# State-space mixer block with memory cross-attention and a feed-forward stage

A Trainium2 kernel in Tile, and a series of changes to it. Each change is traced through the code, then its result is given.

`trunk` runs a mixer (`MixerIn` and the S5 branch), cross-attention to a memory (`Memory` and `stage_b`) and a feed-forward stage (`stage_c`). A `tab` tile of 512 columns holds 2 × `NJ` values, so `T` is 2048 and the mixer works through `NB` = 4 blocks of 512 rows. Projections split each fp32 operand into a high and a low F32R half and add three matmuls in PSUM; ScalarE and VectorE evacuate the results, and GpSimd helps to combine them. Generators in `k.fg` and `k.bg` are interleaved with the projections: `k.step` gives turns only to the first entry of each list, which fixes the order in which instructions are recorded. The framework derives all semaphores from the recorded reads and writes of each tile, and the pools `raw` (4 slots), `t` (58) and `ps` (8) are shared across the stages.

## The inputs

The reference program's inputs, by name, type and shape:

~~~text
x: float32 [1, 2048, 1024]
mem: float32 [1, 256, 1024]
mix_norm_w: float32 [1, 1024]
w_in: float32 [1, 1024, 2828]
s5_lambda_re: float32 [1, 16, 64]
s5_lambda_im: float32 [1, 16, 64]
s5_log_dt: float32 [1, 16]
s5_b_re: float32 [1, 16, 64, 16]
s5_b_im: float32 [1, 16, 64, 16]
s5_c_re: float32 [1, 16, 16, 64]
s5_c_im: float32 [1, 16, 16, 64]
s5_d: float32 [1, 256]
s5_w_glu: float32 [1, 256, 256]
ssd_conv_w: float32 [1, 4, 1792]
ssd_conv_b: float32 [1, 1792]
ssd_dt_bias: float32 [1, 12]
ssd_a_log: float32 [1, 12]
ssd_d: float32 [1, 12]
ssd_norm_w: float32 [1, 768]
w_out: float32 [1, 1024, 1024]
xa_norm_w: float32 [1, 1024]
mem_norm_w: float32 [1, 1024]
xa_wq: float32 [1, 1024, 1024]
xa_wk: float32 [1, 1024, 1024]
xa_wv: float32 [1, 1024, 1024]
xa_wo: float32 [1, 1024, 1024]
ffn_norm_w: float32 [1, 1024]
ffn_w_up: float32 [1, 1024, 5632]
ffn_conv_w: float32 [1, 3, 2816]
ffn_conv_b: float32 [1, 2816]
ffn_w_down: float32 [1, 2816, 1024]
final_norm_w: float32 [1024]
~~~

## The kernel

This version passes the check below. Parts that the changes do not touch are left out, as marked.

~~~python
from contextlib import ExitStack
import numpy as np
import concourse.bass as bass
import concourse.tile as tile
from concourse import mybir
from concourse.masks import make_identity
F32 = mybir.dt.float32
F32R = mybir.dt.float32r
I32 = mybir.dt.int32
AF = mybir.ActivationFunctionType
ALU = mybir.AluOpType
AX = mybir.AxisListType
P = 128
LOG2E = 1.4426950408889634
ROUND = 12582912.0
def flat(a):
    return a.rearrange("p a b -> p (a b)")
def bcol(a, n):
    return a.rearrange("p (a b) -> p a b", b=1).to_broadcast([a.shape[0], a.shape[1], n])
class Kit:
    def __init__(self, tc, cx, n_t, n_raw):
        self.tc, self.nc = tc, tc.nc
        self.V, self.S, self.G, self.TE = tc.nc.vector, tc.nc.scalar, tc.nc.gpsimd, tc.nc.tensor
        ep = cx.enter_context
        self.cp = ep(tc.tile_pool(name="const", bufs=1))
        self.dp = ep(tc.tile_pool(name="dram", bufs=1, space=bass.MemoryType.DRAM))
        self.rp = ep(tc.tile_pool(name="raw", bufs=n_raw))
        self.tp = ep(tc.tile_pool(name="t", bufs=n_t))
        self.pp = ep(tc.tile_pool(name="ps", bufs=8, space=bass.MemoryType.PSUM))
        self.sm = ep(tc.tile_pool(name="small", bufs=4))
        self.fg, self.bg = [], []
        nc = self.nc
        self.ident = self.cp.tile([P, P], F32, name="ident")
        make_identity(nc, self.ident)
        self.m05 = self.cp.tile([P, 1], F32, name="m05")
        nc.vector.memset(self.m05, -0.5)
    def raw(self, n=1024):
        return self.rp.tile([P, n], F32, tag="raw", name="raw")
    def t(self, dt=F32, n=512, p=P):
        return self.tp.tile([p, n], dt, tag="t", name="t")
    def ps(self):
        return self.pp.tile([P, 512], F32, tag="ps", name="ps")
    def step(self, n=1, m=1):
        for lst, k in ((self.fg, n), (self.bg, m)):
            for _ in range(k):
                while lst:
                    try:
                        next(lst[0])
                        break
                    except StopIteration:
                        lst.pop(0)
    def drain(self, bg=False):
        lst = self.bg if bg else self.fg
        while lst:
            try:
                next(lst[0])
            except StopIteration:
                lst.pop(0)
    def halves(self, src, hi, lo):
        self.S.activation(hi, src, AF.Copy)
        self.V.tensor_tensor(lo, src, hi.bitcast(F32), op=ALU.subtract)
    def split(self, src, n=512):
        hi, lo = self.t(F32R, n), self.t(F32R, n)
        self.halves(src, hi, lo)
        return hi, lo
    def split2(self, raw):
        return [self.split(raw[:, 0:512]), self.split(raw[:, 512:1024])]
    def load(self, src):
        raw = self.raw()
        self.nc.sync.dma_start(out=raw, in_=src)
        return raw
    def load2(self, src):
        return self.split2(self.load(src))
    def mm3(self, out, terms, first=True, last=True):
        n = len(terms)
        for i, (lh, ll, rh, rl) in enumerate(terms):
            self.TE.matmul(out, lh, rh, start=first and i == 0, stop=False)
            self.TE.matmul(out, lh, rl, start=False, stop=False)
            self.TE.matmul(out, ll, rh, start=False, stop=last and i == n - 1)
    def rstd(self, out, ss, scale, eps):
        n = out.shape[1]
        self.V.tensor_scalar(out, ss, scale, eps, op0=ALU.mult, op1=ALU.add)
        self.G.tensor_tensor(out, out, self.m05[:, 0:1].to_broadcast([P, n]), op=ALU.pow)
    def norm(self, x, xs, w):
        ss = self.sm.tile([P, 1], F32, tag="ss", name="ss")
        self.S.activation(xs, x, AF.Square, accum_out=ss)
        self.rstd(ss, ss, 1.0 / 1024, 1e-6)
        self.V.scalar_tensor_tensor(xs, x, ss[:, 0:1], w, op0=ALU.mult, op1=ALU.mult)
    def tr4(self, src, hf):
        p = self.ps()
        for q in range(4):
            c = (hf * 4 + q) * 128
            self.TE.transpose(p[:, q * 128:q * 128 + 128], src[:, c:c + 128], self.ident)
        return p
    def exp(self, pool, x, n, tag):
        V = self.V
        def t(nm, dt=F32):
            return pool.tile([P, n], dt, tag=f"{tag}{nm}", name=f"{tag}{nm}")
# ... lines 99 to 113 left out
class MixerIn:
    def __init__(self, k, cx, a, dram, T):
        self.k, self.a, self.d, self.T, self.NB = k, a, dram, T, T // 512
        nc, tc, V, G = k.nc, k.tc, k.V, k.G
        ep = cx.enter_context
        def pool(nm, bufs):
            return ep(tc.tile_pool(name="a" + nm, bufs=bufs, reuse_waits="tile"))
        self.cp, self.up, self.zp, self.sp, self.lp = pool("C", 1), pool("U", 15), pool("Z", 1), pool("S", 2), pool("L", 1)
        cp = self.cp
        c = lambda shape, nm, dt=F32: cp.tile(shape, dt, name=nm)
        self.xw = k.raw()
        G.dma_start(out=self.xw, in_=a["mix_norm_w"].partition_broadcast(P))
        self.cw = c([P, 14, 5], "cw")
        nc.sync.dma_start(out=self.cw, in_=a["ssd_cw"])
        V.tensor_scalar(self.cw, self.cw, 0.5, None, op0=ALU.mult)
        self.dtb = c([12, 1], "dtb")
        nc.sync.dma_start(out=self.dtb, in_=a["ssd_dtb"])
        self.D, self.nw = c([P, 6], "D"), c([P, 6], "nw")
        nc.sync.dma_start(out=self.D, in_=a["ssd_D"])
        nc.sync.dma_start(out=self.nw, in_=a["ssd_nw"])
        V.tensor_scalar(self.nw, self.nw, 0.5, None, op0=ALU.mult)
        al = c([P, 12], "al")
        G.dma_start(out=al, in_=a["ssd_alog"].partition_broadcast(P))
        self.na = c([P, 12], "na")
        V.tensor_scalar(self.na, k.exp(self.sp, al, 12, "ea"), -1.0, None, op0=ALU.mult)
        self.one = c([P, 1], "one")
        V.memset(self.one, 1.0)
        self.tri = c([P, P], "tri")
        V.memset(self.tri, 1.0)
# ... lines 143 to 159 left out
        wdr = c([P, 96], "wdr")
        nc.sync.dma_start(out=wdr, in_=a["w_dt"])
        self.wdh, self.wdl = c([P, 96], "wdh", F32R), c([P, 96], "wdl", F32R)
        k.halves(wdr, self.wdh, self.wdl)
        self.halo = c([P, 14, 3], "halo")
        V.memset(self.halo, 0.0)
        self.pk = [c([P, 4, 44], f"pk{i}") for i in range(2)]
        for q in self.pk:
            V.memset(q, 0.0)
        self.prev = [self.u() for i in range(2)]
        for q in self.prev:
            V.memset(q, 0.0)
    def u(self, n=384, dt=F32):
        return self.up.tile([P, n], dt, tag="u", name="u")
    def norm1(self, t):
        k = self.k
        x = k.load(self.a["x"][t * 128:t * 128 + 128, :])
        xs = k.raw()
        k.norm(x, xs, self.xw)
        return xs
    def norm1_direct(self):
        k = self.k
        hs = [(k.t(F32R), k.t(F32R)) for _ in range(8)]
        for t in range(4):
            xs = self.norm1(t)
            for hf in range(2):
                p = k.tr4(xs, hf)
                for q in range(4):
                    h, l = hs[hf * 4 + q]
                    s, pq = slice(t * 128, t * 128 + 128), p[:, q * 128:q * 128 + 128]
                    k.halves(pq, h[:, s], l[:, s])
        return hs
    def norm1_rest(self):
        k = self.k
        for t in range(4, self.T // 128):
            xs = self.norm1(t)
            yield
            yield
            ht = k.raw()
            for hf in range(2):
                k.S.activation(ht[:, hf * 512:hf * 512 + 512], k.tr4(xs, hf), AF.Copy)
                yield
            b, o = divmod(t * 128, 512)
            k.nc.scalar.dma_start(out=self.d["h1T"][b].rearrange("p (a n) -> p a n", a=8)[:, :, o:o + 128], in_=ht.rearrange("p (a n) -> p a n", a=8))
    def load_h(self, b):
        hs = []
        for c in range(4):
            hs += self.k.load2(self.d["h1T"][b][:, c * 1024:c * 1024 + 1024])
        return hs
    def proj(self, hs, i):
        k = self.k
        w = self.ahead.pop(0)
        self.fetch()
        p = k.ps()
        for part in range(2):
            h, l = w[part]
            k.mm3(p, [(h[:, q * 128:q * 128 + 128], l[:, q * 128:q * 128 + 128], *hs[part * 4 + q]) for q in range(4)], first=part == 0, last=part == 1)
            k.step()
        return p
    def fetch(self):
        if self.order:
            self.ahead.append(self.k.load2(self.a["w_in"][self.order.pop(0)]))
    def conv(self, p, j):
        k, cw = self.k, self.cw
        gb = k.t(n=515)
        k.V.tensor_copy(gb[:, 0:3], self.halo[:, j, :])
        k.S.activation(gb[:, 3:515], p, AF.Copy)
        k.V.tensor_copy(self.halo[:, j, :], gb[:, 512:515])
        xc = k.t()
        k.S.activation(xc, p, AF.Identity, bias=cw[:, j, 4:5], scale=cw[:, j, 3:4])
        for q in (2, 1, 0):
            k.V.scalar_tensor_tensor(xc, gb[:, q:q + 512], cw[:, j, q:q + 1], xc, op0=ALU.mult, op1=ALU.add)
        th = k.t()
        k.S.activation(th, xc, AF.Tanh)
        k.V.scalar_tensor_tensor(xc, th, 1.0, xc, op0=ALU.add, op1=ALU.mult)
        return xc
    def zgate(self, p, i):
        k = self.k
        th = k.t()
        k.S.activation(th, p, AF.Tanh, scale=0.5)
        z = self.zp.tile([P, 512], F32, tag=f"z{i}", name="z")
        k.V.scalar_tensor_tensor(z, th, 1.0, p, op0=ALU.add, op1=ALU.mult)
        return z
    def dtprep(self, hs, b):
        k, V, S, TE = self.k, self.k.V, self.k.S, self.k.TE
        p = k.ps()
        k.mm3(p[0:12, :], [(self.wdh[:, q * 12:q * 12 + 12], self.wdl[:, q * 12:q * 12 + 12], *hs[q]) for q in range(8)])
        df = k.t(p=12)
        S.activation(df, p[0:12, :], AF.Identity, bias=self.dtb[:, 0:1])
        yield
        pt = k.ps()
        for c in range(4):
            TE.transpose(pt[:, c * 12:c * 12 + 12], df[:, c * 128:c * 128 + 128], k.ident[0:12, 0:12])
        sm = lambda nm, dt=F32: self.sp.tile([P, 48], dt, tag=nm, name=nm)
        v, nv = sm("v"), sm("nv")
        V.tensor_copy(v, pt[:, 0:48])
        V.scalar_tensor_tensor(nv, v, -1.0, v, op0=ALU.mult, op1=ALU.min)
        e = k.exp(self.sp, nv, 48, "ed")
        s, s2, q = sm("s"), sm("s2"), sm("q")
        V.tensor_scalar(s, e, 2.0, None, op0=ALU.add)
        V.reciprocal(s, s)
        V.tensor_tensor(s, s, e, op=ALU.mult)
        V.tensor_tensor(s2, s, s, op=ALU.mult)
        V.tensor_scalar(q, s2, 1 / 15., 1 / 13., op0=ALU.mult, op1=ALU.add)
        V.tensor_tensor(q, q, s2, op=ALU.mult)
        for c in (1 / 11., 1 / 9., 1 / 7., 1 / 5., 1 / 3.):
            V.scalar_tensor_tensor(q, q, c, s2, op0=ALU.add, op1=ALU.mult)
        V.scalar_tensor_tensor(q, q, 1.0, s, op0=ALU.add, op1=ALU.mult)
        V.tensor_scalar(v, v, 0.0, None, op0=ALU.max)
        dt, da, acs, hr, nacs, E, cd = sm("dt"), sm("da"), sm("acs"), sm("hr", F32R), sm("nacs"), sm("E"), sm("cd")
        V.scalar_tensor_tensor(dt, q, 2.0, v, op0=ALU.mult, op1=ALU.add)
        r4 = lambda a: a.rearrange("p (a b) -> p a b", b=12)
        V.tensor_tensor(r4(da), r4(dt), self.na.rearrange("p (a b) -> p a b", a=1).to_broadcast([P, 4, 12]), op=ALU.mult)
        yield
        pa = k.ps()
        TE.matmul(pa[:, 0:48], self.tri, da, start=True, stop=True)
        V.tensor_copy(acs, pa[:, 0:48])
        pk = self.pk[b % 2]
        V.tensor_copy(hr, acs)
        V.tensor_copy(pk[:, :, 0:12], r4(hr.bitcast(F32)))
        V.tensor_tensor(pk[:, :, 32:44], r4(acs), r4(hr.bitcast(F32)), op=ALU.subtract)
        yield
        pr = k.ps()
        for c in range(4):
            TE.transpose(pr[0:44, c * 128:c * 128 + 128], pk[:, c, :], k.ident)
        rows = k.t(F32R, p=44)
        S.activation(rows, pr[0:44, :], AF.Copy)
        V.tensor_scalar(nacs, acs, -1.0, None, op0=ALU.mult)
        S.activation(E, acs, AF.Exp)
        pc = k.ps()
        TE.matmul(pc[:, 0:48], self.last, acs, start=True, stop=True)
        S.activation(cd, pc[:, 0:48], AF.Exp)
        self.dd = dict(dt=dt, rows=rows, nacs=nacs, E=E, cd=cd)
        yield
    def ssd(self, b, pr, dd, xs, Bs, Cs, zs, sqacc):
        k, V, S, G, TE = self.k, self.k.V, self.k.S, self.k.G, self.k.TE
        r6 = lambda a: a.rearrange("p (a b) -> p a b", b=64)
        v6 = lambda a, c: bcol(a[:, c * 12 + pr * 6:c * 12 + pr * 6 + 6], 64)
        L = self.lp.tile([P, 4, 6, P], F32, tag="L", name="L")
        for hh in range(6):
            h = pr * 6 + hh
            p = k.ps()
            TE.matmul(p, self.sel[h], dd["rows"], start=True, stop=False)
            TE.matmul(p, self.idr, self.mask, start=False, stop=True)
            for c in range(4):
                S.activation(L[:, c, hh, :], p[:, c * 128:c * 128 + 128], AF.Exp, bias=dd["nacs"][:, c * 12 + h:c * 12 + h + 1])
            yield
        gt = [k.t() for _ in range(3)]
        st = {}
        def stage_in(c):
            cs = slice(c * 128, c * 128 + 128)
            px = k.ps()
            for i in range(3):
                TE.transpose(px[:, i * 128:i * 128 + 128], xs[i][:, cs], k.ident)
            xdt, xdd = self.u(), self.u()
            V.tensor_tensor(r6(xdt), r6(px[:, 0:384]), v6(dd["dt"], c), op=ALU.mult)
            V.tensor_tensor(r6(xdd), r6(xdt), L[:, c, :, 127:128].to_broadcast([P, 6, 64]), op=ALU.mult)
            pB = k.ps()
            for i in range(2):
                TE.transpose(pB[:, i * 128:i * 128 + 128], Bs[i][:, cs], k.ident)
            Bt = self.u(256)
            S.activation(Bt, pB[:, 0:256], AF.Copy)
            st[c] = [xdt, xdd, Bt]
        def stage_cb(c):
            cs = slice(c * 128, c * 128 + 128)
            pc = k.ps()
            for i in range(2):
                TE.matmul(pc[:, i * 128:i * 128 + 128], Bs[i][:, cs], Cs[i][:, cs], start=True, stop=True)
            M = [self.u() for _ in range(2)]
            for i in range(2):
                m3 = M[i].rearrange("p (h l) -> p h l", h=3)
                V.tensor_tensor(m3, L[:, c, i * 3:i * 3 + 3, :], pc[:, i * 128:i * 128 + 128].rearrange("p (h l) -> p h l", h=1).to_broadcast([P, 3, P]), op=ALU.mult)
            st[c].append(M)
        def stage_y(c):
            cs = slice(c * 128, c * 128 + 128)
            xdt, xdd, Bt, M = st[c]
            po = k.ps()
            for i in range(2):
                o = slice(i * 192, i * 192 + 192)
                TE.matmul(po[:, o], Cs[i][:, cs], self.prev[pr][:, o], start=True, stop=True)
            yo = self.u()
            V.tensor_tensor(r6(yo), r6(po[:, 0:384]), v6(dd["E"], c), op=ALU.mult)
            pS = k.ps()
            for i in range(2):
                o = slice(i * 192, i * 192 + 192)
                TE.matmul(pS[:, o], Bt[:, i * 128:i * 128 + 128], xdd[:, o], start=True, stop=True)
            np_ = self.u()
            V.tensor_tensor(r6(np_), r6(self.prev[pr]), v6(dd["cd"], c), op=ALU.mult)
            V.tensor_tensor(np_, pS[:, 0:384], np_, op=ALU.add)
            self.prev[pr] = np_
            pd = k.ps()
            for h in range(6):
                o = slice(h * 64, h * 64 + 64)
                TE.matmul(pd[:, o], M[h // 3][:, (h % 3) * 128:(h % 3) * 128 + 128], xdt[:, o], start=True, stop=True)
            V.tensor_tensor(yo, pd[:, 0:384], yo, op=ALU.add)
            st[c] = yo
        def stage_out(c):
            cs = slice(c * 128, c * 128 + 128)
            yo = st.pop(c)
            py = k.ps()
            for i in range(3):
                TE.transpose(py[:, i * 128:i * 128 + 128], yo[:, i * 128:i * 128 + 128], k.ident)
            for i in range(3):
                j = pr * 3 + i
                V.scalar_tensor_tensor(gt[i][:, cs], xs[i][:, cs], self.D[:, j:j + 1], py[:, i * 128:i * 128 + 128], op0=ALU.mult, op1=ALU.add)
                V.tensor_tensor(gt[i][:, cs], gt[i][:, cs], zs[j][:, cs], op=ALU.mult)
        stage_in(0)
        yield
# ... lines 368 to 380 left out
        for i in range(3):
            j = pr * 3 + i
            if pr == 0 and i == 0:
                S.activation(sqacc, gt[i], AF.Square)
            else:
                sq = k.t()
                S.activation(sq, gt[i], AF.Square)
                V.tensor_tensor(sqacc, sqacc, sq, op=ALU.add)
            S.activation(gt[i], gt[i], AF.Copy, scale=self.nw[:, j:j + 1])
            k.nc.scalar.dma_start(out=self.d["yT"][b * 4:b * 4 + 4, :, 2 + j, :].rearrange("c p n -> p c n"), in_=gt[i].rearrange("p (c n) -> p c n", c=4))
            yield
        if pr == 1:
            for _ in range(4):
                yield
            pq = k.ps()
            for c in range(4):
                TE.matmul(pq[:, c:c + 1], sqacc[:, c * 128:c * 128 + 128], self.one, start=True, stop=True)
            k.rstd(self.d["rs"][:, b * 4:b * 4 + 4], pq[:, 0:4], 0.25 / 768, 1e-6)
            yield
    def run(self, last):
        k = self.k
        one = [0, 1]
        for pr in range(2):
            one += [2 + pr * 3 + i for i in range(3)] + [8 + pr * 3 + i for i in range(3)]
            for i in range(2):
                one += [14 + pr * 2 + i, 18 + pr * 2 + i]
        self.order, self.ahead = one * self.NB, []
        hs = self.norm1_direct()
        self.fetch()
        self.fetch()
        k.bg.insert(0, self.norm1_rest())
        for b in range(self.NB):
            if b:
                hs = self.load_h(b)
            sqacc = self.zp.tile([P, 512], F32, tag="sqa", name="sqa")
            zs = [None] * 6
            dtp = self.dtprep(hs, b)
            next(dtp)
            for i in range(2):
                p = self.proj(hs, i)
                ut = k.t()
                k.S.activation(ut, p, AF.Copy)
                k.nc.scalar.dma_start(out=self.d["u"][i][:, b * 512:b * 512 + 512], in_=ut)
                next(dtp, None)
            for pr in range(2):
                if b == self.NB - 1 and pr == 1:
                    k.bg.append(last)
                for i in range(3):
                    zs[pr * 3 + i] = self.zgate(self.proj(hs, 2 + pr * 3 + i), pr * 3 + i)
                    next(dtp, None)
                xs = [self.conv(self.proj(hs, 8 + pr * 3 + i), pr * 3 + i) for i in range(3)]
                Bs, Cs = [], []
                for i in range(2):
                    Bs.append(self.conv(self.proj(hs, 14 + pr * 2 + i), 6 + pr * 2 + i))
                    Cs.append(self.conv(self.proj(hs, 18 + pr * 2 + i), 10 + pr * 2 + i))
                k.drain()
                k.fg.append(self.ssd(b, pr, self.dd, xs, Bs, Cs, zs, sqacc))
def s5_setup(k, a, d, up, NJ):
    nc, V, G, TE, S = k.nc, k.V, k.G, k.TE, k.S
    sp = d["s5p"]
    sm = lambda nm, dt=F32: sp.tile([P, 16], dt, tag="5" + nm, name=nm)
    def b16(x, n=16):
        return bcol(x, n)
    lr, li, ld = sm("lr"), sm("li"), sm("ld")
    nc.sync.dma_start(out=lr, in_=a["s5_lre"])
    nc.sync.dma_start(out=li, in_=a["s5_lim"])
    G.dma_start(out=ld, in_=a["s5_ldt"].partition_broadcast(P))
    dsk = sp.tile([16, 16], F32, tag="dsk", name="dsk")
    nc.sync.dma_start(out=dsk, in_=a["s5_dT"])
    sgn = sp.tile([P, 1], F32, tag="sgn", name="sgn")
# ... lines 451 to 490 left out
    Xr, Xi, Yr, Yi = (sp.tile([P, 16, 9], F32, tag=n, name=n) for n in ("Xr", "Xi", "Yr", "Yi"))
# ... lines 492 to 495 left out
    tq = sp.tile([P, 16, 4], F32, tag="tq", name="tq")
    def power(o, m, n):
        s, t = o - m, tq[:, :, 0:n]
        br, bi = Xr[:, :, m:m + 1].to_broadcast([P, 16, n]), Xi[:, :, m:m + 1].to_broadcast([P, 16, n])
        ar, ai, xr, xi = Xr[:, :, s:s + n], Xi[:, :, s:s + n], Xr[:, :, o:o + n], Xi[:, :, o:o + n]
        V.tensor_tensor(xr, br, ar, op=ALU.mult)
        V.tensor_tensor(t, bi, ai, op=ALU.mult)
        V.tensor_tensor(xr, xr, t, op=ALU.subtract)
        V.tensor_tensor(xi, br, ai, op=ALU.mult)
        V.tensor_tensor(t, bi, ar, op=ALU.mult)
        V.tensor_tensor(xi, xi, t, op=ALU.add)
# ... lines 507 to 525 left out
    big = lambda nm: sp.tile([P, 16, 16], F32, tag="5" + nm, name=nm)
    b1, b2, Ca, Cb, Ba, Bb = (big(n) for n in ("b1", "b2", "Ca", "Cb", "Ba", "Bb"))
    t2 = up(256).rearrange("p (a b) -> p a b", a=16)
    for t, n in ((b1, "s5_b1"), (b2, "s5_b2"), (Ca, "s5_c1"), (Cb, "s5_c2")):
        nc.sync.dma_start(out=t, in_=a[n])
    V.tensor_scalar(b2, b2, sgn[:, 0:1], None, op0=ALU.mult)
    V.tensor_scalar(Ca, Ca, sgn[:, 0:1], -1.0, op0=ALU.mult, op1=ALU.mult)
# ... lines 533 to 539 left out
    def comb(gs, A, X, B, Y, op):
        def m(v):
            return v[:, gs, :].rearrange("p g (s c) -> p g s c", s=1).to_broadcast([P, 4, 8, 16])
        def n(v):
            return v.rearrange("p g (s c) -> p g s c", c=1).to_broadcast([P, 4, 8, 16])
        o, w = k.t(), k.t()
        o4, w4 = (v.rearrange("p (g s c) -> p g s c", g=4, s=8) for v in (o, w))
        V.tensor_tensor(o4, m(A), n(X), op=ALU.mult)
        V.tensor_tensor(w4, m(B), n(Y), op=ALU.mult)
        V.tensor_tensor(o, o, w, op=op)
        return o
    def put(dst, src):
        G.dma_start(out=dst.rearrange("g p n -> p g n"), in_=src.rearrange("p (g n) -> p g n", g=4))
    for q in range(4):
        gs = slice(q * 4, q * 4 + 4)
        C1 = comb(gs, Ca, Xr[:, gs, 1:9], Cb, Xi[:, gs, 1:9], ALU.add)
        put(d["cct"][gs, :, 0:128], C1)
        yield
        C2 = comb(gs, Cb, Xr[:, gs, 1:9], Ca, Xi[:, gs, 1:9], ALU.subtract)
        put(d["cct"][gs, :, 128:256], C2)
        yield
        p = k.ps()
        for i in range(4):
            g = q * 4 + i
            TE.matmul(p[0:16, i * 128:i * 128 + 16], Ba[:, g, :], Ca[:, g, :], start=True, stop=True)
            TE.matmul(p[0:16, i * 128 + 16:i * 128 + 128], Ba[:, g, :], C1[:, i * 128:i * 128 + 112], start=True, stop=True)
        Ks, td, Tt = k.t(p=16), sp.tile([16, 4, 16], F32, tag="td", name="td"), k.t()
        S.activation(Ks, p[0:16, :], AF.Copy)
        V.tensor_tensor(td, k.ident[0:16, 0:16].rearrange("p (a b) -> p a b", a=1).to_broadcast([16, 4, 16]), bcol(dsk[:, gs], 16), op=ALU.mult)
        k3 = Ks.rearrange("p (g n) -> p g n", g=4)
        V.tensor_tensor(k3[:, :, 0:16], k3[:, :, 0:16], td, op=ALU.add)
        G.memset(Tt, 0.0)
        yield
        t3 = Tt.rearrange("p (g n) -> p g n", g=4)
        for s in range(8):
            nc.sync.dma_start(out=t3[16 * s:16 * s + 16, :, 16 * s:128], in_=k3[:, :, 0:128 - 16 * s])
        yield
        yield
        put(d["cct"][gs, :, 256:384], Tt)
        yield
        for w in range(2):
            if w == 0:
                WT = comb(gs, Ba, Yr[:, gs, 0:8], Bb, Yi[:, gs, 0:8], ALU.add)
            else:
                WT = comb(gs, Ba, Yi[:, gs, 0:8], Bb, Yr[:, gs, 0:8], ALU.subtract)
# ... lines 585 to 589 left out
            S.activation(Ws, p, AF.Copy)
            put(d["ww"][gs, :, w * 128:w * 128 + 128], Ws)
            yield
    r8 = d["r8"]
# ... lines 594 to 597 left out
    Er, Ei = (sp.tile([P, nst + 3, 16], F32, tag=n, name=n) for n in ("Er", "Ei"))
# ... lines 599 to 608 left out
    for gq in range(8):
# ... lines 610 to 614 left out
        for q in range(nst):
            m = 1 << q
            tt = up(256).rearrange("p (g j) -> p g j", g=2)[:, :, 0:m]
            er, ei = bcol(Er[:, 3 + q, gs], m), bcol(Ei[:, 3 + q, gs], m)
            co, so, ci, si = c3[:, :, m:2 * m], s3[:, :, m:2 * m], c3[:, :, 0:m], s3[:, :, 0:m]
            G.tensor_tensor(co, ci, er, op=ALU.mult)
# ... lines 621 to 625 left out
            if q >= 4:
                yield
        for h, v in ((0, c3), (1, s3)):
            G.dma_start(out=d["tab"][gs, :, h, :].rearrange("g p n -> p g n"), in_=v)
        yield
def stage_s5(k, a, d, T):
    nc, V, S, G, TE = k.nc, k.V, k.S, k.G, k.TE
    NJ = T // 8
    JH = NJ // 128
    with ExitStack() as cx:
        bp = cx.enter_context(k.tc.tile_pool(name="s5big", bufs=12, reuse_waits="tile"))
        big = lambda: bp.tile([P, 1024], F32, tag="b", name="b")
        wgr = k.t()
        nc.sync.dma_start(out=wgr, in_=a["w_glu"])
        wgh, wgl = k.split(wgr)
        ut = {}
        for jh in range(JH):
            uf = [big() for _ in range(2)]
            for i in range(2):
                nc.sync.dma_start(out=uf[i], in_=d["u"][i][:, jh * 1024:jh * 1024 + 1024])
            for gh in range(2):
                ut[jh, gh] = big()
# ... lines 648 to 661 left out
        us, vs, kons = {}, {}, {}
        def load(g):
            tab, ww, cct = k.t(), k.t(n=256), k.t(n=384)
            nc.sync.dma_start(out=tab, in_=d["tab"][g].rearrange("p a b -> p (a b)"))
            nc.sync.dma_start(out=ww, in_=d["ww"][g])
            nc.sync.dma_start(out=cct, in_=d["cct"][g])
            kons[g] = (tab, ww, cct)
        def inp(g):
            p = k.ps()
            for jh in range(JH):
                TE.transpose(p[:, jh * 128:jh * 128 + 128], ut[jh, g // 8][:, (g % 8) * 128:(g % 8) * 128 + 128], k.ident)
            us[g] = k.t(n=NJ)
            S.activation(us[g], p[:, 0:NJ], AF.Copy)
# ... lines 675 to 736 left out
        for b in range(T // 512):
            gs = [k.split(gf[i, b]) for i in range(2)]
            for o in range(2):
# ... lines 740 to 743 left out
                V.scalar_tensor_tensor(th, th, 1.0, gf[o, b], op0=ALU.add, op1=ALU.mult)
                G.dma_start(out=d["yT"][b * 4:b * 4 + 4, :, o, :].rearrange("c p n -> p c n"), in_=th.rearrange("p (c n) -> p c n", c=4))
                yield
class Memory:
    def __init__(self, k, a, d):
        self.k, self.a, self.d = k, a, d
    def prep(self):
        k, nc = self.k, self.k.nc
        mw = k.raw()
        k.G.dma_start(out=mw, in_=self.a["mem_norm_w"].partition_broadcast(P))
        self.m = [(k.t(F32R), k.t(F32R)) for _ in range(4)]
        for t in range(2):
            x = k.load(self.a["mem"][t * 128:t * 128 + 128, :])
            xs = k.raw()
            k.norm(x, xs, mw)
            yield
            yield
            for hf in range(2):
                p = k.tr4(xs, hf)
                for q in range(2):
                    h, l = (v.rearrange("p (a m) -> p a m", a=2)[:, :, t * 128:t * 128 + 128] for v in self.m[hf * 2 + q])
                    k.halves(p[:, q * 256:q * 256 + 256].rearrange("p (a m) -> p a m", a=2), h, l)
                yield
    def proj(self, name, n=1):
        k = self.k
        out = [(k.t(F32R), k.t(F32R)) for _ in range(4)]
        for dt in range(8):
            w = k.load2(self.a[name][dt])
            p = k.ps()
            o = p[:, 0:256]
            for part in range(2):
                h, l = w[part]
                terms = []
                for q in range(4):
                    mh, ml = self.m[part * 2 + q // 2]
                    s = slice((q % 2) * 256, (q % 2) * 256 + 256)
                    terms.append((h[:, q * 128:q * 128 + 128], l[:, q * 128:q * 128 + 128], mh[:, s], ml[:, s]))
                k.mm3(o, terms, first=part == 0, last=part == 1)
                k.step(n)
            s = slice((dt % 2) * 256, (dt % 2) * 256 + 256)
            k.halves(o, out[dt // 2][0][:, s], out[dt // 2][1][:, s])
        return out
    def scores(self, K, n=1):
        k = self.k
        for h in range(4):
            W = [k.load2(self.a["wqT"][2 * h + q]) for q in range(2)]
            kh, kl = K[h]
            for f2 in range(4):
                p = k.ps()
                for q in range(2):
                    ft = f2 * 2 + q
                    terms = []
                    for e in range(2):
                        wh, wl = W[e][ft // 4]
                        ws, ks = slice((ft % 4) * 128, (ft % 4) * 128 + 128), slice(e * 256, e * 256 + 256)
                        terms.append((wh[:, ws], wl[:, ws], kh[:, ks], kl[:, ks]))
                    k.mm3(p[:, q * 256:q * 256 + 256], terms)
                go = k.t()
                k.S.activation(go, p, AF.Copy)
                k.nc.scalar.dma_start(out=self.d["G"][f2 * 2:f2 * 2 + 2, :, h * 256:h * 256 + 256].rearrange("a p n -> p a n"), in_=go.rearrange("p (a n) -> p a n", a=2))
                k.step(n)
    def values(self, Vt, n=1):
        k = self.k
        for h in range(4):
            W = [k.load2(self.a["wo"][2 * h + q]) for q in range(2)]
            vh, vl = Vt[h]
            for mt in range(2):
                for nh in range(2):
                    p = k.ps()
                    terms = []
                    for e in range(2):
                        s = slice(e * 256 + mt * 128, e * 256 + mt * 128 + 128)
                        terms.append((vh[:, s], vl[:, s], *W[e][nh]))
                    k.mm3(p, terms)
                    vo = k.t()
                    k.S.activation(vo, p, AF.Copy)
                    k.nc.scalar.dma_start(out=self.d["VW"][2 * h + mt][:, nh * 512:nh * 512 + 512], in_=vo)
                    k.step(n)
def stage_b(k, cx, a, d, T, BT=1024):
    nc, tc, V, S, G = k.nc, k.tc, k.V, k.S, k.G
    NT = T // 128
    ep = cx.enter_context
    bp = ep(tc.tile_pool(name="bB", bufs=9, reuse_waits="tile"))
    t2p = ep(tc.tile_pool(name="bT", bufs=10, reuse_waits="tile"))
    big = lambda: bp.tile([P, 1024], F32, tag="b", name="b")
    r2 = lambda: t2p.tile([P, 512], F32R, tag="t2", name="t2")
    gp = ep(tc.tile_pool(name="bG", bufs=8, reuse_waits="tile"))
    xaw, ffw = big(), big()
    G.dma_start(out=xaw, in_=a["xa_norm_w"].partition_broadcast(P))
    G.dma_start(out=ffw, in_=a["ffn_norm_w"].partition_broadcast(P))
    def loadw(src):
        return [k.load2(src[kt]) for kt in range(8)]
    def evac(src):
        out = []
        for hf in range(2):
            p = k.tr4(src, hf)
            h, l = r2(), r2()
            k.halves(p, h, l)
            out.append((h, l))
        return out
    def proj(act, W, nh, kts):
        p = k.ps()
        terms = []
        for kt in kts:
            h, l = act[kt // 4]
            s = slice((kt % 4) * 128, (kt % 4) * 128 + 128)
            terms.append((h[:, s], l[:, s], *W[kt][nh]))
        k.mm3(p, terms)
        return p
    W = loadw(a["w_out"])
    ys = {}
    def yprep(t):
        raw = k.load(d["yT"][t].rearrange("p a b -> p (a b)"))
        act = []
        for hf in range(2):
            h, l = r2(), r2()
            k.halves(raw[:, hf * 512:hf * 512 + 512], h, l)
            act.append((h, l))
        x = big()
        nc.sync.dma_start(out=x, in_=a["x"][t * 128:t * 128 + 128, :])
        ys[t] = (act, x)
# ... lines 865 to 867 left out
    for t in range(NT):
# ... lines 869 to 878 left out
        if t >= NT - 8:
            kt = t - (NT - 8)
            raw, pair = k.load(d["G"][kt]), []
            for nh in range(2):
                h, l = (gp.tile([P, 512], F32R, tag="g", name="g") if kt >= 6 else k.t(F32R) for _ in range(2))
# ... lines 884 to 887 left out
    def prep(t):
        x, xs = big(), k.raw()
        nc.sync.dma_start(out=x, in_=d["x1"][t * 128:t * 128 + 128, :])
        ss, rs = (k.sm.tile([P, 1], F32, tag=n, name=n) for n in ("sq", "rq"))
        S.activation(xs, x, AF.Square, accum_out=ss)
        k.rstd(rs, ss, 256.0 / 1024, 256.0 * 1e-6)
        V.tensor_tensor(xs, x, xaw, op=ALU.mult)
        st[t] = [x, rs, evac(xs)]
    def scores(t, mid=None):
        x, rs, act = st[t]
        pe = big()
        mx, su = (k.sm.tile([P, 4], F32, tag=n, name=n) for n in ("mx", "su"))
        for nh in range(2):
            if nh and mid:
                mid()
            p = proj(act, Gw, nh, range(8))
            m2, s2 = mx[:, 2 * nh:2 * nh + 2], su[:, 2 * nh:2 * nh + 2]
            V.tensor_reduce(m2, p.rearrange("p (a b) -> p a b", a=2), axis=AX.X, op=ALU.max)
            V.tensor_scalar(m2, m2, rs[:, 0:1], -1.0, op0=ALU.mult, op1=ALU.mult)
            for j in range(2):
                h = 2 * nh + j
                S.activation(pe[:, h * 256:h * 256 + 256], p[:, j * 256:j * 256 + 256], AF.Exp, bias=mx[:, h:h + 1], scale=rs[:, 0:1], accum_out=su[:, h:h + 1])
            V.reciprocal(s2, s2)
            for j in range(2):
                h = 2 * nh + j
                V.tensor_scalar(pe[:, h * 256:h * 256 + 256], pe[:, h * 256:h * 256 + 256], su[:, h:h + 1], None, op0=ALU.mult)
        st[t] = [x, pe]
    def turn(t):
        st[t][1] = evac(st[t][1])
    def pv(t, mid=None):
        x, act = st[t]
        for nh in range(2):
            if nh and mid:
                mid()
            s = slice(nh * 512, nh * 512 + 512)
            V.tensor_tensor(x[:, s], proj(act, Vw, nh, range(8)), x[:, s], op=ALU.add)
        G.dma_start(out=d["x2"][t * 128:t * 128 + 128, :], in_=x)
        xs = k.raw()
        k.norm(x, xs, ffw)
        st[t] = [xs]
    def h3(t):
        xs, = st.pop(t)
        ht = big()
        for hf in range(2):
            S.activation(ht[:, hf * 512:hf * 512 + 512], k.tr4(xs, hf), AF.Copy)
        b, o = divmod(t * 128, BT)
        nc.scalar.dma_start(out=d["h3T"][b].rearrange("kt p n -> p kt n")[:, :, o:o + 128], in_=ht.rearrange("p (a n) -> p a n", a=8))
    prep(0)
    scores(0)
    Vw = loadw(d["VW"])
    prep(1)
    for t in range(NT):
        if t + 1 < NT:
            scores(t + 1, lambda: turn(t))
        else:
            turn(t)
        if t >= 1:
            h3(t - 1)
        pv(t, (lambda: prep(t + 2)) if t + 2 < NT else None)
    h3(NT - 1)
def stage_c(k, cx, a, d, out, T, NF=22, BT=1024, GR=2):
    nc, tc, V, S, G = k.nc, k.tc, k.V, k.S, k.G
    NH, NT = BT // 512, BT // 128
    ep = cx.enter_context
    xp = ep(tc.tile_pool(name="cX", bufs=NT + 1, reuse_waits="tile"))
    t2p = ep(tc.tile_pool(name="cT", bufs=12, reuse_waits="tile"))
    cp = ep(tc.tile_pool(name="cC", bufs=1, reuse_waits="tile"))
    t2 = lambda n=512, dt=F32: t2p.tile([P, n], dt, tag="t2", name="t2")
    cw = cp.tile([P, NF, 4], F32, name="cw")
    nc.sync.dma_start(out=cw, in_=a["ffn_cw"])
    fw = xp.tile([P, 1024], F32, tag="x", name="fw")
    G.dma_start(out=fw, in_=a["final_norm_w"].partition_broadcast(P))
    halo = cp.tile([P, NF, 2], F32, name="halo")
    V.memset(halo, 0.0)
    for b in range(T // BT):
        hs = [k.load2(d["h3T"][b, kt]) for kt in range(8)]
        acc = [None] * NT
        def down(grp):
            for t in range(NT):
                if acc[t] is None:
                    acc[t] = xp.tile([P, 1024], F32, tag="x", name="acc")
                    r0 = b * BT + t * 128
                    nc.sync.dma_start(out=acc[t], in_=d["x2"][r0:r0 + 128, :])
                s = slice((t % 4) * 128, (t % 4) * 128 + 128)
                for nh in range(2):
                    p = k.ps()
                    k.mm3(p, [(ah[t // 4][0][:, s], ah[t // 4][1][:, s], *wd[nh]) for ah, wd in grp])
                    o = acc[t][:, nh * 512:nh * 512 + 512]
                    V.tensor_tensor(o, p, o, op=ALU.add)
# ... lines 977 to 1015 left out
        for t in range(NT):
            xs = k.raw()
            ss = k.sm.tile([P, 1], F32, tag="ss", name="ss")
            S.activation(xs, acc[t], AF.Square, accum_out=ss)
            k.rstd(ss, ss, 1.0 / 1024, 1e-6)
            V.scalar_tensor_tensor(xs, acc[t], ss[:, 0:1], fw, op0=ALU.mult, op1=ALU.mult)
            r0 = b * BT + t * 128
            nc.sync.dma_start(out=out[r0:r0 + 128, :], in_=xs)
def trunk(tc, a, out, T):
    with ExitStack() as cx:
        k = Kit(tc, cx, 58, 4)
        nc = k.nc
        D = lambda shape, nm: k.dp.tile(shape, F32, name=nm)
        NJ = T // 8
        d = dict(h1T=D([T // 512, P, 4096], "h1T"), G=D([8, P, 1024], "Gd"), VW=D([8, P, 1024], "VWd"), u=D([2, P, T], "ud"),
                 yT=D([T // 128, P, 8, 128], "yTd"), x1=D([T, 1024], "x1d"), x2=D([T, 1024], "x2d"), h3T=D([T // 1024, 8, P, 1024], "h3Td"),
                 tab=D([16, P, 2, NJ], "tabd"), ww=D([16, P, 256], "wwd"), cct=D([16, P, 384], "cctd"),
                 rs=k.cp.tile([P, T // 128], F32, name="rs"), r8=k.cp.tile([P, 16], F32, name="r8"))
        mem = Memory(k, a, d)
        with ExitStack() as c2:
            d["s5p"] = c2.enter_context(tc.tile_pool(name="s5p", bufs=1))
            mix = MixerIn(k, c2, a, d, T)
            k.bg.append(s5_setup(k, a, d, mix.u, NJ))
            mix.run(mem.prep())
            k.drain(bg=True)
            K = mem.proj("wk")
            k.drain()
        k.fg.append(stage_s5(k, a, d, T))
        Vt = mem.proj("wv", 2)
        mem.scores(K, 2)
        mem.values(Vt, 2)
        k.drain()
        with ExitStack() as c2:
            stage_b(k, c2, a, d, T)
        with ExitStack() as c2:
            stage_c(k, c2, a, d, out, T)
def layout(inp):
# ... lines 1053 to 1056 left out
    rows = lambda w: w.reshape(-1, 128, 1024)
    w, wu = z("w_in"), z("ffn_w_up")
    bre, bim, cre, cim = z("s5_b_re").transpose(1, 0, 2), z("s5_b_im").transpose(1, 0, 2), z("s5_c_re").transpose(2, 0, 1), z("s5_c_im").transpose(2, 0, 1)
    o = dict(
# ... lines 1061 to 1072 left out
def kernel(**inputs):
# ... lines 1074 to 1076 left out
    T = a["x"].shape[0]
    nc = _bacc.Bacc("TRN2", target_bir_lowering=False, num_devices=1)
    arrays = {f"in_{n}": v for n, v in a.items()}
    aps = {n: nc.dram_tensor(f"in_{n}", v.shape, mybir.dt.from_np(v.dtype), kind="ExternalInput").ap() for n, v in a.items()}
    out = nc.dram_tensor("out", (T, 1024), F32, kind="ExternalOutput").ap()
# ... lines 1082 to 1086 left out
~~~

## The check

Each version is built for the chip and then run in the instruction-level simulator with its race detector on. The run must end, and the outputs must be finite and agree with the reference within bounds. A version can fail by a data race (a PSUM bank conflict among them), a semaphore race, a deadlock, NaN or inf, wrong values, a read of memory that it has not written, or a refusal by the build. The simulator fills memory that was never written with NaN and refuses most reads of bytes that still belong to an earlier tile. Tile gives a tile its slot at its first write; tiles of one tag take their slots in the order in which the code first writes them, while other ready work may be reordered; a deadlock over slots is found when the kernel is built.

## Change 1, to the kernel above

~~~diff
--- before.py
+++ after.py
@@ -222,9 +222,9 @@
     def conv(self, p, j):
         k, cw = self.k, self.cw
         gb = k.t(n=515)
-        k.V.tensor_copy(gb[:, 0:3], self.halo[:, j, :])
+        k.G.tensor_copy(gb[:, 0:3], self.halo[:, j, :])
         k.S.activation(gb[:, 3:515], p, AF.Copy)
-        k.V.tensor_copy(self.halo[:, j, :], gb[:, 512:515])
+        k.G.tensor_copy(self.halo[:, j, :], gb[:, 512:515])
         xc = k.t()
         k.S.activation(xc, p, AF.Identity, bias=cw[:, j, 4:5], scale=cw[:, j, 3:4])
         for q in (2, 1, 0):
@@ -246,7 +246,6 @@
         k.mm3(p[0:12, :], [(self.wdh[:, q * 12:q * 12 + 12], self.wdl[:, q * 12:q * 12 + 12], *hs[q]) for q in range(8)])
         df = k.t(p=12)
         S.activation(df, p[0:12, :], AF.Identity, bias=self.dtb[:, 0:1])
-        yield
         pt = k.ps()
         for c in range(4):
             TE.transpose(pt[:, c * 12:c * 12 + 12], df[:, c * 128:c * 128 + 128], k.ident[0:12, 0:12])
@@ -344,7 +343,7 @@
                 o = slice(i * 192, i * 192 + 192)
                 TE.matmul(pS[:, o], Bt[:, i * 128:i * 128 + 128], xdd[:, o], start=True, stop=True)
             np_ = self.u()
-            V.tensor_tensor(r6(np_), r6(self.prev[pr]), v6(dd["cd"], c), op=ALU.mult)
+            G.tensor_tensor(r6(np_), r6(self.prev[pr]), v6(dd["cd"], c), op=ALU.mult)
             V.tensor_tensor(np_, pS[:, 0:384], np_, op=ALU.add)
             self.prev[pr] = np_
             pd = k.ps()
~~~

The change moves the two halo copies in `conv` and the `cd`-times-`prev` product in `stage_y` from the vector engine to GpSimd, and drops the first `yield` of `dtprep`. Two things are to be checked: whether every operand of the moved instructions lies in SBUF with `gb`, `halo` and `np_` still accessed in order, and whether the shortened `dtprep` sets `self.dd` before `ssd` takes it.

`gb` comes from `k.t()`, `self.halo` from pool `aC`, `np_` and `self.prev[pr]` from `self.u()`, and `dd["cd"]` from `self.sp`. Of the pools in `Kit` and `MixerIn`, only `self.pp` is opened in PSUM. The Trainium skill's "GPSIMD Engine Reference" denies GpSimd any PSUM access; the PSUM reads, `p` in the `AF.Copy` and `pS[:, 0:384]` in the addition, stay on ScalarE and VectorE. The first copy reads `halo[:, j, :]`; the second overwrites it from `gb[:, 512:515]`, which ScalarE wrote. These are recorded accesses, so the second copy waits for both, and the addition waits for the product in `np_`.

`dtprep` now has three yields. `next(dtp)` is call one, and `next(dtp, None)` at `i` = 0 and 1 are calls two and three. Call three passes `self.dd = dict(`; the six later calls return the default `None`. `ssd` takes `self.dd` ten projections afterwards. The previous block's `ssd` holds its own dictionary.

Verdict: it passes the check.

Result: the version passed the check.

## Change 2, on top of change 1

~~~diff
--- before.py
+++ after.py
@@ -194,13 +194,12 @@
         for t in range(4, self.T // 128):
             xs = self.norm1(t)
             yield
-            yield
             ht = k.raw()
             for hf in range(2):
                 k.S.activation(ht[:, hf * 512:hf * 512 + 512], k.tr4(xs, hf), AF.Copy)
                 yield
             b, o = divmod(t * 128, 512)
-            k.nc.scalar.dma_start(out=self.d["h1T"][b].rearrange("p (a n) -> p a n", a=8)[:, :, o:o + 128], in_=ht.rearrange("p (a n) -> p a n", a=8))
+            k.G.dma_start(out=self.d["h1T"][b].rearrange("p (a n) -> p a n", a=8)[:, :, o:o + 128], in_=ht.rearrange("p (a n) -> p a n", a=8))
     def load_h(self, b):
         hs = []
         for c in range(4):
@@ -208,17 +207,13 @@
         return hs
     def proj(self, hs, i):
         k = self.k
-        w = self.ahead.pop(0)
-        self.fetch()
+        w = k.load2(self.a["w_in"][i])
         p = k.ps()
         for part in range(2):
             h, l = w[part]
             k.mm3(p, [(h[:, q * 128:q * 128 + 128], l[:, q * 128:q * 128 + 128], *hs[part * 4 + q]) for q in range(4)], first=part == 0, last=part == 1)
             k.step()
         return p
-    def fetch(self):
-        if self.order:
-            self.ahead.append(self.k.load2(self.a["w_in"][self.order.pop(0)]))
     def conv(self, p, j):
         k, cw = self.k, self.cw
         gb = k.t(n=515)
@@ -384,29 +379,19 @@
             else:
                 sq = k.t()
                 S.activation(sq, gt[i], AF.Square)
-                V.tensor_tensor(sqacc, sqacc, sq, op=ALU.add)
+                G.tensor_tensor(sqacc, sqacc, sq, op=ALU.add)
             S.activation(gt[i], gt[i], AF.Copy, scale=self.nw[:, j:j + 1])
-            k.nc.scalar.dma_start(out=self.d["yT"][b * 4:b * 4 + 4, :, 2 + j, :].rearrange("c p n -> p c n"), in_=gt[i].rearrange("p (c n) -> p c n", c=4))
+            G.dma_start(out=self.d["yT"][b * 4:b * 4 + 4, :, 2 + j, :].rearrange("c p n -> p c n"), in_=gt[i].rearrange("p (c n) -> p c n", c=4))
             yield
         if pr == 1:
-            for _ in range(4):
-                yield
             pq = k.ps()
             for c in range(4):
                 TE.matmul(pq[:, c:c + 1], sqacc[:, c * 128:c * 128 + 128], self.one, start=True, stop=True)
             k.rstd(self.d["rs"][:, b * 4:b * 4 + 4], pq[:, 0:4], 0.25 / 768, 1e-6)
             yield
-    def run(self, last):
+    def run(self):
         k = self.k
-        one = [0, 1]
-        for pr in range(2):
-            one += [2 + pr * 3 + i for i in range(3)] + [8 + pr * 3 + i for i in range(3)]
-            for i in range(2):
-                one += [14 + pr * 2 + i, 18 + pr * 2 + i]
-        self.order, self.ahead = one * self.NB, []
         hs = self.norm1_direct()
-        self.fetch()
-        self.fetch()
         k.bg.insert(0, self.norm1_rest())
         for b in range(self.NB):
             if b:
@@ -419,14 +404,11 @@
                 p = self.proj(hs, i)
                 ut = k.t()
                 k.S.activation(ut, p, AF.Copy)
-                k.nc.scalar.dma_start(out=self.d["u"][i][:, b * 512:b * 512 + 512], in_=ut)
-                next(dtp, None)
+                k.G.dma_start(out=self.d["u"][i][:, b * 512:b * 512 + 512], in_=ut)
+                next(dtp)
             for pr in range(2):
-                if b == self.NB - 1 and pr == 1:
-                    k.bg.append(last)
                 for i in range(3):
                     zs[pr * 3 + i] = self.zgate(self.proj(hs, 2 + pr * 3 + i), pr * 3 + i)
-                    next(dtp, None)
                 xs = [self.conv(self.proj(hs, 8 + pr * 3 + i), pr * 3 + i) for i in range(3)]
                 Bs, Cs = [], []
                 for i in range(2):
@@ -625,7 +607,7 @@
             if q >= 4:
                 yield
         for h, v in ((0, c3), (1, s3)):
-            G.dma_start(out=d["tab"][gs, :, h, :].rearrange("g p n -> p g n"), in_=v)
+            nc.sync.dma_start(out=d["tab"][gs, :, h, :].rearrange("g p n -> p g n"), in_=v)
         yield
 def stage_s5(k, a, d, T):
     nc, V, S, G, TE = k.nc, k.V, k.S, k.G, k.TE
@@ -755,14 +737,11 @@
             x = k.load(self.a["mem"][t * 128:t * 128 + 128, :])
             xs = k.raw()
             k.norm(x, xs, mw)
-            yield
-            yield
             for hf in range(2):
                 p = k.tr4(xs, hf)
                 for q in range(2):
                     h, l = (v.rearrange("p (a m) -> p a m", a=2)[:, :, t * 128:t * 128 + 128] for v in self.m[hf * 2 + q])
                     k.halves(p[:, q * 256:q * 256 + 256].rearrange("p (a m) -> p a m", a=2), h, l)
-                yield
     def proj(self, name, n=1):
         k = self.k
         out = [(k.t(F32R), k.t(F32R)) for _ in range(4)]
@@ -799,7 +778,7 @@
                     k.mm3(p[:, q * 256:q * 256 + 256], terms)
                 go = k.t()
                 k.S.activation(go, p, AF.Copy)
-                k.nc.scalar.dma_start(out=self.d["G"][f2 * 2:f2 * 2 + 2, :, h * 256:h * 256 + 256].rearrange("a p n -> p a n"), in_=go.rearrange("p (a n) -> p a n", a=2))
+                k.G.dma_start(out=self.d["G"][f2 * 2:f2 * 2 + 2, :, h * 256:h * 256 + 256].rearrange("a p n -> p a n"), in_=go.rearrange("p (a n) -> p a n", a=2))
                 k.step(n)
     def values(self, Vt, n=1):
         k = self.k
@@ -816,7 +795,7 @@
                     k.mm3(p, terms)
                     vo = k.t()
                     k.S.activation(vo, p, AF.Copy)
-                    k.nc.scalar.dma_start(out=self.d["VW"][2 * h + mt][:, nh * 512:nh * 512 + 512], in_=vo)
+                    k.G.dma_start(out=self.d["VW"][2 * h + mt][:, nh * 512:nh * 512 + 512], in_=vo)
                     k.step(n)
 def stage_b(k, cx, a, d, T, BT=1024):
     nc, tc, V, S, G = k.nc, k.tc, k.V, k.S, k.G
@@ -930,7 +909,7 @@
         for hf in range(2):
             S.activation(ht[:, hf * 512:hf * 512 + 512], k.tr4(xs, hf), AF.Copy)
         b, o = divmod(t * 128, BT)
-        nc.scalar.dma_start(out=d["h3T"][b].rearrange("kt p n -> p kt n")[:, :, o:o + 128], in_=ht.rearrange("p (a n) -> p a n", a=8))
+        G.dma_start(out=d["h3T"][b].rearrange("kt p n -> p kt n")[:, :, o:o + 128], in_=ht.rearrange("p (a n) -> p a n", a=8))
     prep(0)
     scores(0)
     Vw = loadw(d["VW"])
@@ -1035,10 +1014,11 @@
             d["s5p"] = c2.enter_context(tc.tile_pool(name="s5p", bufs=1))
             mix = MixerIn(k, c2, a, d, T)
             k.bg.append(s5_setup(k, a, d, mix.u, NJ))
-            mix.run(mem.prep())
-            k.drain(bg=True)
+            mix.run()
+            mem.prep()
             K = mem.proj("wk")
             k.drain()
+            k.drain(bg=True)
         k.fg.append(stage_s5(k, a, d, T))
         Vt = mem.proj("wv", 2)
         mem.scores(K, 2)
~~~

The change loads `w_in` tiles inside `proj` instead of ahead, makes `mem.prep` a plain call after `mix.run`, drains `bg` later, and moves several DMAs and an addition between engines. Two things are to be checked: whether exactly three `next(dtp)` calls carry `dtprep` to `self.dd` without exhausting it, and whether the slots of tags `t` and `raw` suffice while `mem.prep`, `mem.proj` and `ssd` overlap.

In the version it starts from, `dtprep` has three yields. `run` calls `next(dtp)` once before the loop and once for each of two `i`. The third call passes `self.dd = dict(` and stops at the last yield; no fourth call exists, so the bare `next` never raises.

Tag `t` has 58 slots. In `run` there are 16 for `hs`, 4 for the current weights, 14 for two sets of `xs`, `Bs` and `Cs`, 3 for `gt`, 2 for `rows`, 1 for `self.mask` and 3 for the tiles behind `self.sel`: 43, plus a few working tiles. After `run`, `hs` is dead: `self.m` 8, `out` 8, weights 4, the last `ssd` 12 with `gt`, `rows` and `sq`, and 4 for `self.mask` and the tiles behind `self.sel` make 36.

Tag `raw` holds `xw`, `xs`, `ht` and one weight load: four. `norm1_rest` needs 12 × 3 + 1 = 37 turns and block 0 gives 44, so `xw` is free before `mem.prep` takes `mw`, `x` and `xs`. `k.drain(bg=True)` still stands inside `c2`, so `s5_setup` ends with its pools open.

Verdict: it passes the check.

Result: the version passed the check.

## Change 3, on top of change 2

~~~diff
--- before.py
+++ after.py
@@ -194,12 +194,13 @@
         for t in range(4, self.T // 128):
             xs = self.norm1(t)
             yield
+            yield
             ht = k.raw()
             for hf in range(2):
                 k.S.activation(ht[:, hf * 512:hf * 512 + 512], k.tr4(xs, hf), AF.Copy)
                 yield
             b, o = divmod(t * 128, 512)
-            k.G.dma_start(out=self.d["h1T"][b].rearrange("p (a n) -> p a n", a=8)[:, :, o:o + 128], in_=ht.rearrange("p (a n) -> p a n", a=8))
+            k.nc.scalar.dma_start(out=self.d["h1T"][b].rearrange("p (a n) -> p a n", a=8)[:, :, o:o + 128], in_=ht.rearrange("p (a n) -> p a n", a=8))
     def load_h(self, b):
         hs = []
         for c in range(4):
@@ -526,11 +527,11 @@
         o, w = k.t(), k.t()
         o4, w4 = (v.rearrange("p (g s c) -> p g s c", g=4, s=8) for v in (o, w))
         V.tensor_tensor(o4, m(A), n(X), op=ALU.mult)
-        V.tensor_tensor(w4, m(B), n(Y), op=ALU.mult)
+        G.tensor_tensor(w4, m(B), n(Y), op=ALU.mult)
         V.tensor_tensor(o, o, w, op=op)
         return o
     def put(dst, src):
-        G.dma_start(out=dst.rearrange("g p n -> p g n"), in_=src.rearrange("p (g n) -> p g n", g=4))
+        nc.sync.dma_start(out=dst.rearrange("g p n -> p g n"), in_=src.rearrange("p (g n) -> p g n", g=4))
     for q in range(4):
         gs = slice(q * 4, q * 4 + 4)
         C1 = comb(gs, Ca, Xr[:, gs, 1:9], Cb, Xi[:, gs, 1:9], ALU.add)
@@ -550,12 +551,9 @@
         k3 = Ks.rearrange("p (g n) -> p g n", g=4)
         V.tensor_tensor(k3[:, :, 0:16], k3[:, :, 0:16], td, op=ALU.add)
         G.memset(Tt, 0.0)
-        yield
         t3 = Tt.rearrange("p (g n) -> p g n", g=4)
         for s in range(8):
             nc.sync.dma_start(out=t3[16 * s:16 * s + 16, :, 16 * s:128], in_=k3[:, :, 0:128 - 16 * s])
-        yield
-        yield
         put(d["cct"][gs, :, 256:384], Tt)
         yield
         for w in range(2):
~~~

The change restores a `yield` and the scalar-queue store in `norm1_rest`, moves one `comb` product to GpSimd and `put` to the sync queue, and removes three yields around `Tt`. Two things are to be checked: whether `G.memset`, the eight shifted copies and `put` on `Tt` stay ordered without those yields, and whether `norm1_rest` writes each `h1T` block before `load_h` reads it.

A `yield` only hands over the turn; the memset, the eight copies and `put` stand in the same order without it. `G.memset(Tt, 0.0)` writes all of `Tt`, copy `s` writes partitions 16`s` to 16`s`+15 from column 16`s`, and `put` reads everything. The copies are disjoint from each other. The Trainium skill's "DMA: Bandwidth & Descriptors" says a shared queue does not order two DMAs, only the full completion count does. The framework records write after write for the copies and read after write for `put`, and waits on those completions. In `comb`, the GpSimd product reads SBUF tiles and writes `w`; `V.tensor_tensor(o, o, w, op=op)` waits for it.

`norm1_rest` is first in `bg` and yields four times per tile, so tile number `k` is stored in turn 4`k`+1. A block has 22 projections of two steps: 44 turns. `load_h(1)` needs four tiles, stored by turn 17 of 44; `load_h(2)` needs eight, by 33 of 88; `load_h(3)` needs twelve, by 49 of 132. Each recorded store precedes its read.

Verdict: it passes the check.

Result: the version passed the check.

## Change 4, on top of change 2

~~~diff
--- before.py
+++ after.py
@@ -392,7 +392,7 @@
     def run(self):
         k = self.k
         hs = self.norm1_direct()
-        k.bg.insert(0, self.norm1_rest())
+        k.bg.append(self.norm1_rest())
         for b in range(self.NB):
             if b:
                 hs = self.load_h(b)
@@ -526,11 +526,11 @@
         o, w = k.t(), k.t()
         o4, w4 = (v.rearrange("p (g s c) -> p g s c", g=4, s=8) for v in (o, w))
         V.tensor_tensor(o4, m(A), n(X), op=ALU.mult)
-        V.tensor_tensor(w4, m(B), n(Y), op=ALU.mult)
+        G.tensor_tensor(w4, m(B), n(Y), op=ALU.mult)
         V.tensor_tensor(o, o, w, op=op)
         return o
     def put(dst, src):
-        G.dma_start(out=dst.rearrange("g p n -> p g n"), in_=src.rearrange("p (g n) -> p g n", g=4))
+        nc.sync.dma_start(out=dst.rearrange("g p n -> p g n"), in_=src.rearrange("p (g n) -> p g n", g=4))
     for q in range(4):
         gs = slice(q * 4, q * 4 + 4)
         C1 = comb(gs, Ca, Xr[:, gs, 1:9], Cb, Xi[:, gs, 1:9], ALU.add)
@@ -550,12 +550,9 @@
         k3 = Ks.rearrange("p (g n) -> p g n", g=4)
         V.tensor_tensor(k3[:, :, 0:16], k3[:, :, 0:16], td, op=ALU.add)
         G.memset(Tt, 0.0)
-        yield
         t3 = Tt.rearrange("p (g n) -> p g n", g=4)
         for s in range(8):
             nc.sync.dma_start(out=t3[16 * s:16 * s + 16, :, 16 * s:128], in_=k3[:, :, 0:128 - 16 * s])
-        yield
-        yield
         put(d["cct"][gs, :, 256:384], Tt)
         yield
         for w in range(2):
~~~

The change appends `norm1_rest` to `bg` instead of inserting it at the front, moves one `comb` product to GpSimd and `put` to the sync queue, and removes three yields around `Tt`. Two things are to be checked: whether `norm1_rest`, queued behind `s5_setup`, writes each `h1T` block before `load_h` reads it, and whether the memset, copies and `put` on `Tt` stay ordered.

`trunk` appends `s5_setup` to `bg` before `mix.run()`, so `k.bg.append(self.norm1_rest())` stands second, and `step` advances only `lst[0]` until it is exhausted. Block 0 makes 22 projections with two steps each: 44 turns of `bg` before `hs = self.load_h(b)` at `b` = 1.

The printed yields of `s5_setup` are five per `q`, over four `q`: 20. In the `gq` loop, doubling `m` must fill `NJ` = 256 columns, so `nst` is 8; `q` = 4 to 7 yield, and the end yields once: 5 × 8 = 40. That is 60 yields against 44 turns.

On `Tt`, the memset, the eight disjoint copies and `put` keep their code order and their recorded dependencies, so that place holds.

At `load_h(1)`, `norm1_rest` has not taken a turn and no store to `h1T[1]` has been issued. The read comes first in the code, so no dependency makes it wait; the later store only waits for the read. The first load of 128 × 1024 values therefore reads DRAM that nothing has written, all of it NaN. On a chip it would read stale bytes and compute wrong values.

Verdict: it produces NaN or inf.

Result: the version produced NaN or inf.

~~~text
NonfiniteError: h1T_79 has 131072 nan elements, 100%
~~~
